# A change to a kernel

A Trainium2 kernel in Tile. Each change is traced through the code before it is run; then its result is given, and at the end why.

## The inputs

From the reference program:

~~~python
D_MODEL = 1024
BATCH = 1
SEQ = 512
DEPTH = 2
GRID_W = 64
CTX_LEN = 256
NORM_EPS = 1e-6
HEAD_DIM = 64
DIFF_HEADS = 4
DIFF_VDIM = 2 * HEAD_DIM
DIFF_WIDTH = DIFF_HEADS * DIFF_VDIM
DIFF_PROJ = 3 * DIFF_WIDTH
DIFF_SUBLN_EPS = 1e-5
Q_BLOCK = 128
ROPE_BASE = 10000.0
ROPE_AXIS_DIM = HEAD_DIM // 2
RWKV_HEADS = 8
RWKV_WIDTH = RWKV_HEADS * HEAD_DIM
DECAY_LORA = 64
ICLR_LORA = 64
GATE_LORA = 128
RWKV_PROJ = 3 * RWKV_WIDTH + DECAY_LORA + ICLR_LORA + GATE_LORA
RWKV_SPLITS = (RWKV_WIDTH, 2 * RWKV_WIDTH, 3 * RWKV_WIDTH, 3 * RWKV_WIDTH + DECAY_LORA, 3 * RWKV_WIDTH + DECAY_LORA + ICLR_LORA)
RWKV_GN_EPS = 64e-5
EVEN_PROJ = DIFF_PROJ + RWKV_PROJ
MIX_WIDTH = DIFF_WIDTH + RWKV_WIDTH
SSM_INNER = 2 * D_MODEL
SSM_HEAD_DIM = 64
SSM_HEADS = SSM_INNER // SSM_HEAD_DIM
SSM_GROUPS = 4
SSM_HEADS_PER_GROUP = SSM_HEADS // SSM_GROUPS
SSM_STATE = 128
SSM_CONV = 5
SSM_CHUNK = 128
SSM_CONV_CH = SSM_INNER + 2 * SSM_GROUPS * SSM_STATE
SSM_NORM_EPS = 1e-5
~~~

The reference program's inputs, by name, type and shape:

~~~text
x: float32 [1, 512, 1024]
c: float32 [1, 1024]
ctx: float32 [1, 256, 1024]
c_ctx: float32 [1024]
ada_w: float32 [2, 1024, 6144]
ada_b: float32 [2, 6144]
norm_mix: float32 [2, 1024]
norm_ffn: float32 [2, 1024]
ev_w_in: float32 [1, 1024, 3328]
ev_w_out: float32 [1, 1024, 1024]
diff_lambda: float32 [1, 4, 64]
diff_subln: float32 [1, 128]
rwkv_mu: float32 [1, 2, 1792]
rwkv_w0: float32 [1, 2, 512]
rwkv_w_up: float32 [1, 2, 64, 512]
rwkv_a0: float32 [1, 2, 512]
rwkv_a_up: float32 [1, 2, 64, 512]
rwkv_g_up: float32 [1, 128, 512]
rwkv_k_k: float32 [1, 512]
rwkv_k_a: float32 [1, 512]
rwkv_r_k: float32 [1, 8, 64]
rwkv_ln_w: float32 [1, 512]
rwkv_ln_b: float32 [1, 512]
ssm_w_in: float32 [1, 1024, 5184]
ssm_conv_w: float32 [1, 5, 3072]
ssm_conv_b: float32 [1, 3072]
ssm_dt_bias: float32 [1, 2, 32]
ssm_a_log: float32 [1, 2, 32]
ssm_d: float32 [1, 32]
ssm_norm_w: float32 [1, 2048]
ssm_w_out: float32 [1, 2048, 1024]
ffn_w_up: float32 [2, 1024, 5632]
ffn_conv_w: float32 [2, 3, 2816]
ffn_conv_b: float32 [2, 2816]
ffn_w_down: float32 [2, 2816, 1024]
final_norm: float32 [1024]
~~~

## The kernel

This version passes the check below. Parts that the changes do not touch are left out, as marked.

~~~python
import math
from contextlib import ExitStack
import numpy as np
import concourse.bass as bass
from concourse import mybir
F32 = mybir.dt.float32
F32R = mybir.dt.float32r
BF16 = mybir.dt.bfloat16
AF = mybir.ActivationFunctionType
ALU = mybir.AluOpType
AX = mybir.AxisListType
PSUM = bass.MemoryType.PSUM
DRAM = bass.MemoryType.DRAM
D = 1024
KD = 8
NCTX = 256
NLAT = 512
T = 768
# ... lines 19 to 21 left out
NH = 22
EPS = 1e-6
# ... lines 24 to 45 left out
def shape_constants():
# ... lines 47 to 58 left out
    tok = np.arange(NLAT)
# ... lines 60 to 65 left out
    put("rs", sign * np.sin(ang.astype(np.float64)))
    return c
def host_layout(inp):
# ... lines 69 to 75 left out
    for name, key in (
        ("ada_b", "ada_b"), ("norm_mix", "norm_mix"), ("norm_ffn", "norm_ffn"), ("final_norm", "final_norm"),
        ("mu", "rwkv_mu"), ("w0", "rwkv_w0"), ("a0", "rwkv_a0"), ("k_k", "rwkv_k_k"), ("k_a", "rwkv_k_a"),
# ... lines 79 to 88 left out
    cT = np.ascontiguousarray(np.stack([f["c"][0], f["c_ctx"]], axis=-1).reshape(KD, 128, 2).transpose(1, 0, 2))
    lora = np.concatenate([f["rwkv_w_up"][0], f["rwkv_a_up"][0]], axis=1).transpose(1, 0, 2)
    return {
        "xT": xT, "cT": cT, "par": par, "lamv": np.broadcast_to(f["diff_lambda"].reshape(1, 256), (128, 256)).copy(), "cst": shape_constants(),
        "ada_w": f["ada_w"], "ev_w_in": f["ev_w_in"][0], "ev_w_out": f["ev_w_out"][0],
        "lora": np.ascontiguousarray(lora), "g_up": f["rwkv_g_up"][0],
# ... lines 95 to 102 stand in the diff
    if dump is None:
        def dump(name, ap):
            return None
    def act(o, i, func, bias=0.0, scale=1.0, **kw):
        S.activation(out=o, in_=i, func=func, bias=bias, scale=scale, **kw)
    def tt(o, x, y, op):
        V.tensor_tensor(out=o, in0=x, in1=y, op=op)
    def ts(o, x, s1, op0, s2=None, op1=None):
        if op1 is None:
            V.tensor_scalar(out=o, in0=x, scalar1=s1, scalar2=None, op0=op0)
        else:
            V.tensor_scalar(out=o, in0=x, scalar1=s1, scalar2=s2, op0=op0, op1=op1)
    def stt(o, x, s, y, op0, op1):
        V.scalar_tensor_tensor(out=o, in0=x, scalar=s, in1=y, op0=op0, op1=op1)
    def split(hi, lo, src):
        act(hi, src, AF.Copy)
        tt(lo, src, hi.bitcast(F32), ALU.subtract)
    HALF = ((0, slice(0, 64), slice(64, 128)), (1, slice(64, 128), slice(0, 64)))
    MUL, ADD, SUB, MAX, MIN = ALU.mult, ALU.add, ALU.subtract, ALU.max, ALU.min
    with ExitStack() as es:
        cp = es.enter_context(tc.tile_pool(name="cp", bufs=1))
        wp = es.enter_context(tc.tile_pool(name="wp", bufs=2))
        pd = None
        wsp = None
        dr = es.enter_context(tc.tile_pool(name="dr", bufs=1, space=DRAM))
        par = cp.tile([128, NPAR], F32, name="par")
        cst = cp.tile([128, NCST - 1024], F32, name="cst")
        SY.dma_start(out=par, in_=a["par"])
        SY.dma_start(out=cst, in_=a["cst"][:, 0:NCST - 1024])
        def P(name, i=0, n=1):
            o, w = PCOLS[name]
            return par[:, o + i:o + i + n]
# ... lines 135 to 141 left out
        ones = small[:, 0:1]
        mod = cp.tile([128, 2, 48, 2], F32, name="mod")
        am = cp.tile([128, 2, 2, 8, 2], F32, name="am")
# ... lines 145 to 147 left out
        SY.dma_start(out=ct, in_=a["cT"])
        act(cs[:, :, 0:2], ct, AF.Silu)
        def wload(src, k, m):
            w = wsp.tile([128, 8, 128], F32, tag="ws", name="ws", bufs=3)
            SY.dma_start(out=w[:, 0:k, 0:m], in_=src.rearrange("(k p) m -> p k m", p=128))
            return w[:, 0:k, 0:m]
        def wsplit(src, k):
            w = wload(src, k, 128)
            hi = wsp.tile([128, 8, 128], F32R, tag="wh", name="wh")[:, 0:k, :]
            lo = wsp.tile([128, 8, 128], F32R, tag="wl", name="wl")[:, 0:k, :]
            split(hi, lo, w)
            return hi, lo
        def mm3(ps, whl, xhl, k0, nk, segs, first=True, last=True, xk0=0):
            wh, wl = whl
            xh, xl = xhl
            for k in range(nk):
                for j, (w, x) in enumerate(((wh, xh), (wh, xl), (wl, xh))):
                    for po, lo, hi in segs:
                        PE.matmul(ps[:, po:po + hi - lo], lhsT=w[:, k0 + k, :], rhs=x[:, xk0 + k, lo:hi],
                                  start=(first and k == 0 and j == 0), stop=(last and k == nk - 1 and j == 2))
        def mm3k(blocks, xhl, nk):
            xh, xl = xhl
            for k in range(nk) if isinstance(nk, int) else nk:
                for whl, dsts in blocks:
                    for j, (w, x) in enumerate(((whl[0], xh), (whl[0], xl), (whl[1], xh))):
                        for o, lo, hi in dsts:
                            PE.matmul(o, lhsT=w[:, k, :], rhs=x[:, k, lo:hi], start=(k == 0 and j == 0),
                                      stop=(k == KD - 1 and j == 2))
        DSEG = ((256, 0, NCTX), (512, NCTX, T))
        LSEG = ((512, 0, NLAT),)
        LSEG_OFF = ((512, NCTX, T),)
        def dense_ps():
            return pd.tile([128, 1024], F32, tag="d", name="dps")
        def ada_out(ps, layer, b0):
# ... lines 182 to 184 left out
            tt(mod[:, layer, b0:b0 + 4, :],
               ps[:, 128:256].rearrange("p (g c) -> p g c", g=4)[:, :, 0:2],
               P("ada_b", layer * 48 + b0, 4).unsqueeze(2).to_broadcast([128, 4, 2]), ADD)
        def ada(layer, blocks, psf, pool):
            for b0 in blocks:
                ps = psf()
                src = a["ada_w"][layer][:, b0 * 128:(b0 + 4) * 128].rearrange("(k p) m -> p k m", p=128)
                for k0 in range(0, KD, 2):
                    w = pool.tile([128, 2, 512], F32, tag="aws", name="aws", bufs=8)
                    SY.dma_start(out=w, in_=src[:, k0:k0 + 2, :])
                    for k in range(2):
                        for g in range(4):
                            PE.matmul(ps[32 * g:32 * g + 32, 0:128], lhsT=cs[:, k0 + k, :], rhs=w[:, k, g * 128:(g + 1) * 128],
                                      start=(k0 + k == 0), stop=(k0 + k == KD - 1))
                ada_out(ps, layer, b0)
        def prep_am(layer, which, pname, k0=0, n=8):
            b0 = 8 + 24 * which + k0
            stt(am[:, layer, which, k0:k0 + n], mod[:, layer, b0:b0 + n, :], 1.0,
                P(pname, layer * 8 + k0, n).unsqueeze(2).to_broadcast([128, n, 2]), ADD, MUL)
        def rsqrt_small(v, n, pool=None):
# ... lines 205 to 210 left out
            ts(t, t, -0.5, MUL, 1.5, ADD)
            tt(r, r, t, MUL)
            return r
        def bcast_rows(ps, off, r, nt):
            for i in range(nt):
                PE.matmul(ps[:, off + i * 128:off + (i + 1) * 128], lhsT=r[:, i:i + 1].to_broadcast([128, 128]),
                          rhs=ident, start=True, stop=True)
        def bcast_heads(ps, off, r, nt):
            for i in range(nt):
                for e in range(2):
                    PE.matmul(ps[64 * e:64 * e + 64, off + i * 128:off + (i + 1) * 128],
                              lhsT=r[:, 2 * i + e:2 * i + e + 1].to_broadcast([128, 64]), rhs=ident, start=True, stop=True)
        def norm_rows(x, sqf, n, nk, col, scale, eps, ps=None, pool=None):
            nt = n // 128
            if ps is None:
                ps = dense_ps()
            for k in range(nk):
                sq = sqf(k)
                act(sq, x(k), AF.Square)
                for i in range(nt):
                    PE.matmul(ps[:, 16 * i:16 * i + 1], lhsT=sq[:, i * 128:(i + 1) * 128], rhs=col,
                              start=(k == 0 and i == 0), stop=(k == nk - 1 and i == nt - 1))
            v = (pool or wp).tile([128, 48], F32, tag="rsv", name="rsv", bufs=2)[:, 0:nt]
            ts(v, ps[:, 0:16 * nt].rearrange("p (i c) -> p i c", c=16)[:, :, 0], scale, MUL, eps, ADD)
            r = rsqrt_small(v, nt, pool)
# ... lines 236 to 273 stand in the diff
        gd = dr.tile([128, 4, T], F32, name="gd")
        rwd = dr.tile([128, 4, T], F32, name="rwd")
        ePO, PO = ExitStack(), []
        def outw(m, k0):
            src = a["ev_w_out"][k0 * 128:(k0 + 4) * 128, m * 128:(m + 1) * 128]
            w = PO[0].tile([128, 4, 128], F32, tag="ow", name="ow", bufs=2)
            SY.dma_start(out=w, in_=src.rearrange("(k p) m -> p k m", p=128))
            hi = PO[0].tile([128, 4, 128], F32R, tag="oh", name="oh", bufs=2)
            lo = PO[0].tile([128, 4, 128], F32R, tag="ol", name="ol", bufs=2)
            split(hi, lo, w)
            return hi, lo
        with ExitStack() as e0:
            pr0 = e0.enter_context(tc.tile_pool(name="pr0", bufs=1))
            wa = pr0.tile([128, 2, T], F32, name="wa")
            G.memset(wa, 0.0)
            lora = pr0.tile([128, 2, 512], F32, name="lora")
            with ExitStack() as e1:
                pd = e1.enter_context(tc.tile_pool(name="pd", bufs=2, space=PSUM))
                wsp = e1.enter_context(tc.tile_pool(name="wsp", bufs=2))
                p0 = e1.enter_context(tc.tile_pool(name="p0", bufs=1))
                pp = e1.enter_context(tc.tile_pool(name="pp", bufs=2, space=PSUM))
                hh = p0.tile([128, KD, T], F32R, name="hh")
# ... lines 296 to 313 stand in the diff
                    SY.dma_start(out=lora, in_=a["lora"])
                    first_ps = [dense_ps(), dense_ps()]
                    mm3k([(w, [(ps[:, po:po + hi - lo], lo, hi) for po, lo, hi in DSEG]) for w, ps in zip(first_w, first_ps)],
                         (hh, hl), KD)
                    first_ps = dict(zip((8, 4), first_ps))
                dump("mod0", mod[:, 0, 0:16, :])
                dump("h0", hh.bitcast(F32))
                dump("h0l", hl.bitcast(F32))
                if stop == "h0":
                    return
                hs = (hh, hl)
                p0 = e1.enter_context(tc.tile_pool(name="p0b", bufs=1))
                rot = p0.tile([128, 1024], F32, name="rot")
                SY.dma_start(out=rot, in_=a["cst"][:, NCST - 1024:NCST])
# ... lines 328 to 330 left out
                SY.dma_start(out=lsrc[:, 0:256], in_=a["lamv"])
# ... lines 332 to 336 left out
                tt(lam[:, 4:5], lam[:, 3:4], lam[:, 2:3], SUB)
                lam_init = 0.8 - 0.6 * math.exp(0.0)
                ts(lam[:, 5:6], lam[:, 4:5], -lam_init, ADD)
                nlam = lam[:, 5:6]
                subw = p0.tile([128, 1], F32, name="subw")
                ts(subw, P("subln"), 1.0 - lam_init, MUL)
                def proj0(m, base):
                    if base == 0 and m in first_ps:
                        return first_ps.pop(m)
                    ps = dense_ps()
                    w = wsplit(a["ev_w_in"][:, base + m * 128:base + (m + 1) * 128], KD)
                    mm3(ps, w, hs, 0, KD, DSEG)
                    return ps
                def rope(ps, nm):
                    o = p0.tile([128, T], F32, tag=nm, name=nm, bufs=2)
                    act(o[:, 0:NCTX], ps[:, 256:512], AF.Copy)
                    sh = p0.tile([128, NLAT], F32, tag="rsh", name="rsh", bufs=1)
                    V.stream_shuffle(sh, ps[:, 512:1024], [(i + 16) % 32 for i in range(32)])
                    tt(o[:, NCTX:T], ps[:, 512:1024], rot[:, 0:512], MUL)
                    tt(sh, sh, rot[:, 512:1024], MUL)
                    tt(o[:, NCTX:T], o[:, NCTX:T], sh, ADD)
                    return o
                def tr_evac(src_cols, hi, lo):
                    n = len(src_cols)
                    ps = pp.tile([128, 512], F32, tag="t", name="tps", bufs=1)
# ... lines 362 to 380 left out
                def softmax_units(qs, ks, q0, nq, nk, vbase, aTh, aTl):
# ... lines 382 to 385 left out
                    for m, own, oth in HALF:
                        off = m * nk
# ... lines 388 to 408 left out
                def attention(h, qs, ks, vT):
# ... lines 410 to 414 left out
                    for q0, nqt, nk, o0 in ((0, 2, 256, 0), (256, 4, T, 256)):
# ... lines 416 to 419 left out
                        po = pp.tile([128, 512], F32, tag="t", name="tps", bufs=1)
# ... lines 421 to 426 left out
                    rs = norm_rows(lambda k: ot, lambda k: p0.tile([128, T], F32, tag="sqa", name="sqa", bufs=1),
                                   T, 1, ones, 1.0 / 128, 1e-5, ps=pp.tile([128, 1536], F32, tag="s", name="s", bufs=1)[:, 0:1024])
# ... lines 429 to 456 left out
                for j in (4, 5, 6, 7, 0, 1, 2, 3, 8, 9, 10, 11):
# ... lines 458 to 464 left out
                    if j == 7:
                        ps = pp.tile([128, 1536], F32, tag="s", name="s", bufs=1)
                        for m, kr in enumerate(krs):
                            sq = p0.tile([128, T], F32, tag="sqa", name="sqa", bufs=1)
# ... lines 469 to 495 left out
            with ExitStack() as e2:
                pw = e2.enter_context(tc.tile_pool(name="pw", bufs=1))
# ... lines 498 to 500 left out
                ZB, EB, AB, CA = 12, 1, 3, 10
# ... lines 502 to 537 left out
                first = {}
# ... lines 539 to 624 left out
                def invert(mt):
# ... lines 626 to 644 left out
                    for st_ in range(2):
                        for u2 in range(2):
# ... lines 647 to 657 left out
                            for i in range(2):
                                dst, src = (dt_[B1[i], us, :], mp[B1[i]]) if st_ == 0 else (mt[B0[i], us, 32:64], mp[B0[i]])
# ... lines 660 to 766 left out
                def finish(tq, q, n_):
                    xps = (gps, fps)[n_ % 2]
                    y = yts[tq // 256 * 256][:, :, tq % 256:tq % 256 + 128]
                    yc = xps()
                    for m in range(4):
                        PE.matmul(yc[:, m, :], lhsT=cen, rhs=y[:, m, :], start=True, stop=True)
                    sq = pw.tile([128, 4, 128], F32, tag="kb", name="sq", bufs=ZB)
                    act(sq, yc, AF.Square)
                    tt(y, yc, q[:, :, 1, :], MUL)
                    ps = xps()
                    for m in range(4):
                        PE.matmul(ps[:, 0, 2 * m:2 * m + 2], lhsT=sq[:, m, :], rhs=bd[:, ::64], start=(m == 0), stop=(m == 3))
                    v = wp.tile([128, 48], F32, tag="rsv", name="rsv", bufs=2)[:, 0:8]
                    ts(v, ps[:, 0, 0:8], 1.0 / 64, MUL, 64e-5, ADD)
                    r = rsqrt_small(v, 8)
                    ps = xps()
                    bcast_heads(ps.rearrange("p m t -> p (m t)"), 0, r, 4)
                    tt(y, y, ps, MUL)
                    tt(y, y, q[:, :, 0, :], ADD)
                    SY.dma_start(out=rwd[:, :, tq:tq + 128], in_=y)
# ... lines 787 to 804 left out
                def ada_gen():
                    loads = [(layer, b0, k0) for layer, lo in ((0, 16), (1, 0)) for b0 in range(lo, 48, 4) for k0 in range(0, KD, 2)]
                    ws = {}
                    def load(i):
                        if i < len(loads):
                            layer, b0, k0 = loads[i]
                            src = a["ada_w"][layer][:, b0 * 128:(b0 + 4) * 128].rearrange("(k p) m -> p k m", p=128)
# ... lines 812 to 831 left out
                def att_part(ath, atl, m):
                    wh, wl = outw(m, 0)
# ... lines 834 to 848 left out
                for gi in range(3):
# ... lines 850 to 859 left out
                    for c in range(4):
# ... lines 861 to 868 left out
                        if gi == 2:
                            done = {0: (0, 128), 1: (), 2: (512, 384), 3: (640, 256)}[c]
                            for tq in done:
                                finish(tq, finish_pre(tq), tq // 128)
# ... lines 873 to 875 left out
                        if gi == 1 and c == 3:
# ... lines 877 to 880 left out
                            po = ePO.enter_context(tc.tile_pool(name="po", bufs=1, side="right"))
                            PO.append(po)
                            ath = po.tile([128, 4, T], F32R, name="ath")
                            atl = po.tile([128, 4, T], F32R, name="atl")
                            for k in range(4):
                                f = po.tile([128, T], F32, tag="xp", name="xp", bufs=2)
                                SY.dma_start(out=f, in_=attd[:, k, :])
                                split(ath[:, k, :], atl[:, k, :], f)
                        if gi == 2:
                            att_part(ath, atl, 2 * c)
                            att_part(ath, atl, 2 * c + 1)
                    cks, mt = nxt, nmt
                if stop == "rwkv":
                    dump("rw", rwd)
                    dump("mod", mod)
                    return
# ... lines 897 to 921 stand in the diff
                    cw = [P("ffn_cw", layer * 66 + i * 22 + j) for i in range(3)]
                    act(t, ps[:, off:1024], AF.Identity, bias=P("ffn_cb", layer * 22 + j), scale=cw[1])
                    for c, lo, hi in segs:
                        stt(t[:, lo + 1:hi], ps[:, off + lo:off + hi - 1], cw[0], t[:, lo + 1:hi], MUL, ADD)
                        stt(t[:, lo:hi - 1], ps[:, off + lo + 1:off + hi], cw[2], t[:, lo:hi - 1], MUL, ADD)
# ... lines 927 to 945 stand in the diff
            split(dst[0][:, k, :], dst[1][:, k, :], f)
# ... lines 947 to 953 stand in the diff
                mix = (pm.tile([128, 4, T], F32R, name="mh"), pm.tile([128, 4, T], F32R, name="ml"))
                for k in range(4):
# ... lines 956 to 978 stand in the diff
            pxl = es.enter_context(tc.tile_pool(name="pxl", bufs=1, side="right"))
            xl = pxl.tile([128, KD, NLAT], F32, name="xl")
            for m in range(KD):
                G.tensor_copy(out=xl[:, m, :], in_=x[:, m, NCTX:T])
            with ExitStack() as e:
                pd = e.enter_context(tc.tile_pool(name="pd3", bufs=2, space=PSUM))
                ps_ = e.enter_context(tc.tile_pool(name="ps3", bufs=4, space=PSUM))
                wsp = e.enter_context(tc.tile_pool(name="wsp3", bufs=2, side="right"))
                ph = e.enter_context(tc.tile_pool(name="ph", bufs=1, side="right"))
                h1 = (ph.tile([128, KD, T], F32R, name="h1h"), ph.tile([128, KD, T], F32R, name="h1l"))
                ch = ph.tile([128, NLAT], F32R, name="ch")
                eh = ph.tile([128, NLAT], F32R, name="eh")
# ... lines 991 to 997 left out
                for d, nm in ((0, "triu"), (1, "tril")):
                    ts(mneg[:, d], C(nm), 2.0 ** 100, MUL, -2.0 ** 100, ADD)
# ... lines 1000 to 1002 left out
                ts(cwh, P("conv_w", 0, 120), 0.5, MUL)
                ts(cbh, P("conv_b", 0, 24), 0.5, MUL)
                pa = e.enter_context(tc.tile_pool(name="pa", bufs=1, side="right"))
                WIN = a["ssm_w_in"]
                def sps():
                    return ps_.tile([128, 512], F32, tag="s", name="sps")
                def wsplit_g(w):
                    hi = wsp.tile([128, 8, 128], F32R, tag="wh", name="wh", bufs=2)
                    lo = wsp.tile([128, 8, 128], F32R, tag="wl", name="wl", bufs=2)
# ... lines 1012 to 1014 left out
                    G.tensor_tensor(out=lo, in0=w, in1=hi.bitcast(F32), op=SUB)
                    return hi, lo
                def wload_g(src, k, m):
                    w = wsp.tile([128, 8, 128], F32, tag="ws", name="ws", bufs=2)
                    w = w.rearrange("p k m -> p (k m)")[:, 0:k * m].rearrange("p (k m) -> p k m", m=m)
                    SY.dma_start(out=w, in_=src.rearrange("(k p) m -> p k m", p=128))
                    return w
                XS = ((256, 0, NCTX), (512, NCTX, T))
                def conv_silu(ps, segs, ci, cv, o):
                    for off, n in segs:
                        o_ = 0 if off == segs[0][0] else segs[0][1]
                        v = cv[:, o_:o_ + n]
                        act(v, ps[:, off:off + n], AF.Identity, bias=cbh[:, ci:ci + 1], scale=cwh[:, 48 + ci:49 + ci])
                        for i in (0, 1, 3, 4):
                            s_ = i - 2
                            a0, a1 = max(0, -s_), n - max(0, s_)
                            stt(v[:, a0:a1], ps[:, off + a0 + s_:off + a1 + s_], cwh[:, i * 24 + ci:i * 24 + ci + 1], v[:, a0:a1], MUL, ADD)
                    act(o, cv, AF.Tanh)
                    stt(o, o, 1.0, cv, ADD, MUL)
                XF, SZ, BF, CF, GY, GN = {}, {}, {}, {}, {}, {}
                def cv_tile():
                    return pa.tile([128, T], F32, tag="cv", name="cv", bufs=1)
                def item_x(j):
# ... lines 1038 to 1040 left out
                    return dict(src=WIN[:, 2048 + j * 128:2176 + j * 128], k=KD, m=128, evac=evac, dst="dense", seg=XS)
                def item_b(g):
# ... lines 1043 to 1045 left out
                    return dict(src=WIN[:, 4096 + g * 128:4224 + g * 128], k=KD, m=128, evac=evac, dst="dense", seg=XS)
                def item_c(g):
                    def evac(ps):
                        CF[g] = pa.tile([128, NLAT], F32, tag="cf", name="cf", bufs=2)
                        conv_silu(ps, ((512, 512),), 20 + g, cv_tile()[:, 0:NLAT], CF[g])
                    return dict(src=WIN[:, 4608 + g * 128:4736 + g * 128], k=KD, m=128, evac=evac, dst="dense", seg=((512, NCTX, T),))
                def item_z(j):
                    def evac(ps):
                        SZ[j] = pa.tile([128, NLAT], F32, tag="sz", name="sz", bufs=2)
                        act(SZ[j], ps[:, 512:1024], AF.Tanh, scale=0.5)
                        stt(SZ[j], SZ[j], 1.0, ps[:, 512:1024], ADD, MUL)
                    return dict(src=WIN[:, j * 128:(j + 1) * 128], k=KD, m=128, evac=evac, dst="dense", seg=((512, NCTX, T),))
                def item_o(g, m0):
# ... lines 1059 to 1068 stand in the diff
                        gh, gl = GN[it["out"]]
                        for k in range(4):
                            for j, (w, x) in enumerate(((wh, gh), (wh, gl), (wl, gh))):
                                PE.matmul(ps[:, 512 * h:512 * h + 512], lhsT=w[:, k, h * 128:(h + 1) * 128], rhs=x[k],
                                          start=(k == 0 and j == 0), stop=(k == 3 and j == 2))
                        return
                    xh, xlo = h1
                    for k in range(4 * h, 4 * h + 4):
                        for j, (w, x) in enumerate(((wh, xh), (wh, xlo), (wl, xh))):
                            for po, lo, hi in it["seg"]:
                                PE.matmul(ps[:, po:po + hi - lo], lhsT=w[:, k, :], rhs=x[:, k, lo:hi],
                                          start=(k == 0 and j == 0), stop=(k == KD - 1 and j == 2))
                def load_item(it):
                    if it is not None and "raw" not in it and "w" not in it:
                        it["raw"] = wload_g(it["src"], it["k"], it["m"])
                def split_item(it):
                    if it is not None and "w" not in it:
                        load_item(it)
                        it["w"] = wsplit_g(it["raw"])
                def dense_stream(items):
                    prev = None
                    for n, it in enumerate(items):
                        nxt = items[n + 1] if n + 1 < len(items) else None
                        nx2 = items[n + 2] if n + 2 < len(items) else None
                        split_item(it)
                        load_item(nxt)
                        ps = dense_ps()
                        mm_half(it, ps, 0)
                        if prev is not None:
                            prev[0]["evac"](prev[1])
                        yield
                        split_item(nxt)
                        load_item(nx2)
                        mm_half(it, ps, 1)
                        prev = (it, ps)
                        yield
                    prev[0]["evac"](prev[1])
                def dt_chain(pt, psd):
                    n = T // 2
                    def tl(nm):
                        return pt.tile([128, n], F32, name=nm)
# ... lines 1110 to 1114 left out
                    act(na, P("a_log"), AF.Exp)
                    ts(na, na, -1.0, MUL)
# ... lines 1117 to 1194 left out
                def scan(u):
# ... lines 1196 to 1265 left out
                    def ex_act(h, pss):
                        exs = []
                        for d in range(2):
                            ix = d * 32 + h0 + h
                            x_ = pb.tile([128, 512], F32, tag="ex", name="ex", bufs=2)
# ... lines 1271 to 1275 left out
                    def m_of(exs):
                        m_ = pb.tile([128, 512], F32, tag="m_", name="m_", bufs=3)
# ... lines 1278 to 1332 left out
                    m0 = m_of(x0)
# ... lines 1334 to 1342 left out
                    d0 = yd_mm(0, (m0, m1))
# ... lines 1344 to 1357 left out
                    if jj == 1:
                        psn = sps()
                        for x4 in range(4):
                            sq = pb.tile([128, 512], F32, tag="t%d" % (x4 % 2), name="t")
                            act(sq, GY[4 * g + x4], AF.Square)
                            for i in range(4):
                                PE.matmul(psn[:, 16 * i:16 * i + 1], lhsT=sq[:, i * 128:(i + 1) * 128], rhs=ones,
# ... lines 1365 to 1367 left out
                        ts(v, psn[:, 0:64].rearrange("p (i c) -> p i c", c=16)[:, :, 0], 1.0 / 512, MUL, 1e-5, ADD)
                        r_ = rsqrt_small(v, 4)
                        psb = sps()
                        bcast_rows(psb, 0, r_, 4)
                        yield
                        his, los = [], []
                        for x4 in range(4):
                            j = 4 * g + x4
                            gv = GY[j]
                            gl = pb.tile([128, 512], F32R, tag="gl", name="gl", bufs=4)
                            gh = pb.tile([128, 512], F32R, tag="gh", name="gh", bufs=4)
                            stt(gv, gv, P("norm_w", j), psb, MUL, MUL)
                            act(gh, gv, AF.Copy)
                            tt(gl, gv, gh.bitcast(F32), SUB)
# ... lines 1382 to 1388 stand in the diff
                with tc.tile_pool(name="pn", bufs=1, side="right") as pn:
                    wdt = pn.tile([128, 8, 192], F32, name="wdt")
                    wd = [pn.tile([128, 8, 192], F32R, name="wd%d" % i) for i in range(2)]
                    G.memset(wdt[:, :, 0:64], 0.0)
# ... lines 1393 to 1409 stand in the diff
                    g, jj = divmod(u, 2)
                    its = []
                    if u > 0:
                        its += [item_z(2 * u), item_z(2 * u + 1)]
                    if u < 7:
# ... lines 1415 to 1417 left out
                    if g > 0 and jj == 0 and g < 3:
                        its += [item_o(g - 1, m0) for m0 in range(0, KD, 2)]
                    if u == 7:
                        its += [item_o(2, m0) for m0 in range(0, KD, 2)]
                    units.append(its)
                counts = [2 * len(its) for its in units]
                dg_ = dense_stream(pre + [it for its in units for it in its])
                with tc.tile_pool(name="pt", bufs=1) as pt:
                    dtg = dt_chain(pt, psd)
                    next(dtg)
                    first_items[0]["evac"](psx[0])
                    next(dtg)
                    first_items[1]["evac"](psx[1])
# ... lines 1431 to 1438 left out
                    for _ in range(3):
                        next(dg_)
                pb_ = e.enter_context(tc.tile_pool(name="pb", bufs=1, side="right"))
                PT["pb"] = pb_
                for u in range(8):
# ... lines 1444 to 1451 left out
                            done += 1
                        if i < n - 1:
                            next(dg_, None)
                    for _ in sg_:
                        pass
# ... lines 1457 to 1466 stand in the diff
            dump("xa1", xl)
        with ExitStack() as e:
# ... lines 1469 to 1488 stand in the diff
    import concourse.tile as _tile
    from concourse.bass_utils import run_bass_kernel_spmd as _run
    arrays = {f"in_{k}": v for k, v in host_layout(inputs).items()}
    nc = _bacc.Bacc("TRN2", target_bir_lowering=False, num_devices=1)
    aps = {k[3:]: nc.dram_tensor(k, v.shape, mybir.dt.from_np(v.dtype), kind="ExternalInput").ap() for k, v in arrays.items()}
# ... lines 1494 to 1498 left out
    return np.ascontiguousarray(o.transpose(2, 1, 0)).reshape(1, NLAT, D)
~~~

## The check

Each version is built for the chip and then run in the instruction-level simulator with its race detector on. The run must end, and the outputs must be finite and agree with the reference within bounds. A version can fail by a data race, a semaphore race, a deadlock, NaN or inf, wrong values, a read of memory that it has not written, or a refusal by the build. The simulator fills memory that was never written with NaN and refuses most reads of bytes that still belong to an earlier tile. Tile gives a tile its slot at its first write; tiles of one tag take their slots in the order in which the code first writes them, while other ready work may be reordered; a deadlock over slots is found when the kernel is built.

## Change 1, to the kernel above

~~~diff
--- before.py
+++ after.py
@@ -95,8 +95,9 @@
         "ssm_w_in": f["ssm_w_in"][0], "ssm_w_out": f["ssm_w_out"][0],
         "ffn_w_up": f["ffn_w_up"], "ffn_w_down": f["ffn_w_down"],
     }
-SEG_ALL = ((1, 0, NCTX), (0, NCTX, T))
+SEG_ALL = ((0, NCTX, T), (1, 0, NCTX))
 SEG_LAT = ((0, 0, NLAT),)
+SEG_HALF = ((0, 0, 256), (0, 256, 512))
 def build(tc, a, out, dump=None, stop=None):
     nc = tc.nc
     V, S, G, PE, SY = nc.vector, nc.scalar, nc.gpsimd, nc.tensor, nc.sync
@@ -236,38 +237,37 @@
             bcast_rows(ps, 1024 - n, r, nt)
             return ps[:, 1024 - n:1024]
         class SqSum:
-            def __init__(self, pool, n):
-                self.pool, self.n, self.k = pool, n, 0
-                self.acc = pool.tile([128, n], F32, tag="nacc", name="nacc", bufs=1)
+            def __init__(self, pool, lo, hi, nm=""):
+                self.pool, self.lo, self.hi, self.nm, self.first = pool, lo, hi, nm, True
+                self.acc = pool.tile([128, hi - lo], F32, tag="nacc" + nm, name="nacc", bufs=1)
             def add(self, xk):
-                if self.k == 0:
+                xk = xk[:, self.lo:self.hi]
+                if self.first:
                     act(self.acc, xk, AF.Square)
                 else:
-                    sq = self.pool.tile([128, self.n], F32, tag="nsq", name="nsq", bufs=2)
+                    sq = self.pool.tile([128, self.hi - self.lo], F32, tag="nsq" + self.nm, name="nsq", bufs=2)
                     act(sq, xk, AF.Square)
                     tt(self.acc, self.acc, sq, ADD)
-                self.k += 1
-            def finish(self, ps=None):
-                nt = self.n // 128
-                if ps is None:
-                    ps = dense_ps()
+                self.first = False
+            def finish(self, ps, off):
+                nt = (self.hi - self.lo) // 128
+                c0 = 16 * (self.lo // 128)
                 for i in range(nt):
-                    PE.matmul(ps[:, 16 * i:16 * i + 1], lhsT=self.acc[:, i * 128:(i + 1) * 128], rhs=ones,
+                    PE.matmul(ps[:, c0 + 16 * i:c0 + 16 * i + 1], lhsT=self.acc[:, i * 128:(i + 1) * 128], rhs=ones,
                               start=(i == 0), stop=(i == nt - 1))
                 v = wp.tile([128, 48], F32, tag="rsv", name="rsv", bufs=2)[:, 0:nt]
-                ts(v, ps[:, 0:16 * nt].rearrange("p (i c) -> p i c", c=16)[:, :, 0], 1.0 / D, MUL, EPS, ADD)
+                ts(v, ps[:, c0:c0 + 16 * nt].rearrange("p (i c) -> p i c", c=16)[:, :, 0], 1.0 / D, MUL, EPS, ADD)
                 r = rsqrt_small(v, nt)
-                bcast_rows(ps, 1024 - self.n, r, nt)
-                return ps[:, 1024 - self.n:1024]
-        def modulate(pool, x, h, rs, layer, which, segs, n, ks=range(KD)):
+                bcast_rows(ps, off + self.lo, r, nt)
+        def modulate(pool, x, h, rs, layer, which, segs, ks=range(KD)):
             hh, hl = h
             for k in ks:
-                u = pool.tile([128, n], F32, tag="nu", name="nu", bufs=2)
                 for c, lo, hi in segs:
+                    u = pool.tile([128, 512], F32, tag="nu", name="nu", bufs=3)[:, 0:hi - lo]
                     b = mod[:, layer, 24 * which + k, c:c + 1]
-                    stt(u[:, lo:hi], x[:, k, lo:hi], am[:, layer, which, k, c:c + 1], rs[:, lo:hi], MUL, MUL)
-                    act(hh[:, k, lo:hi], u[:, lo:hi], AF.Identity, bias=b)
-                    stt(hl[:, k, lo:hi], u[:, lo:hi], b, hh[:, k, lo:hi].bitcast(F32), ADD, SUB)
+                    stt(u, x[:, k, lo:hi], am[:, layer, which, k, c:c + 1], rs[:, lo:hi], MUL, MUL)
+                    act(hh[:, k, lo:hi], u, AF.Identity, bias=b)
+                    stt(hl[:, k, lo:hi], u, b, hh[:, k, lo:hi].bitcast(F32), ADD, SUB)
         projd = dr.tile([4, 128, 4, T], F32, name="projd")
         attd = dr.tile([128, 4, T], F32, name="attd")
         xd = dr.tile([128, KD, T], F32, name="xd")
@@ -296,18 +296,20 @@
                 hl = p0.tile([128, KD, T], F32R, name="hl")
                 with tc.tile_pool(name="px", bufs=1) as px:
                     x = px.tile([128, KD, T], F32, name="x")
-                    nsq = SqSum(px, T)
+                    nsq = SqSum(px, 0, T)
                     for k in range(KD):
                         SY.dma_start(out=x[:, k, :], in_=a["xT"][:, k, :])
                         nsq.add(x[:, k, :])
-                    rs = nsq.finish(pp.tile([128, 1536], F32, tag="s", name="s", bufs=1)[:, 0:1024])
+                    rs = pp.tile([128, 1536], F32, tag="s", name="s", bufs=1)
+                    nsq.finish(rs, 256)
+                    rs = rs[:, 256:1024]
                     def t_ps():
                         return pp.tile([128, 512], F32, tag="t", name="tps", bufs=1)
                     first_w = []
                     for k0 in (0, 4):
                         ada(0, (k0, 8 + k0), t_ps, px)
                         prep_am(0, 0, "norm_mix", k0, 4)
-                        modulate(px, x, (hh, hl), rs, 0, 0, SEG_ALL, T, range(k0, k0 + 4))
+                        modulate(px, x, (hh, hl), rs, 0, 0, SEG_ALL, range(k0, k0 + 4))
                         if k0 == 0:
                             for m in (8, 4):
                                 first_w.append(wsplit(a["ev_w_in"][:, m * 128:(m + 1) * 128], KD))
@@ -897,25 +899,37 @@
         def residual(x, ps, layer, gidx, m, segs, off):
             for c, lo, hi in segs:
                 stt(x[:, m, lo:hi], ps[:, off + lo:off + hi], mod[:, layer, gidx * 8 + m, c:c + 1], x[:, m, lo:hi], MUL, ADD)
-        def ffn(layer, x, nsq, segs, n, msegs, pool, after):
+        def norm_start(pool, norms, x, hs, layer, which, off, segs, blocks):
+            ps = dense_ps()
+            for sn, seg in zip(norms, segs):
+                sn.finish(ps, off)
+                modulate(pool, x, hs, ps[:, off:1024], layer, which, (seg,))
+                for k in range(KD):
+                    for f in blocks:
+                        f(k, seg[1], seg[2])
+        def dense_block(whl, hs, ps, off):
+            def f(k, lo, hi):
+                for j, (w, x) in enumerate(((whl[0], hs[0]), (whl[0], hs[1]), (whl[1], hs[0]))):
+                    PE.matmul(ps[:, off + lo:off + hi], lhsT=w[:, k, :], rhs=x[:, k, lo:hi],
+                              start=(k == 0 and j == 0), stop=(k == KD - 1 and j == 2))
+            return f
+        def ffn(layer, x, norms, segs, nsegs, n, msegs, pool, after):
             off = 1024 - n
             hs = (pool.tile([128, KD, n], F32R, name="fhh"), pool.tile([128, KD, n], F32R, name="fhl"))
             up = a["ffn_w_up"][layer]
             dn = a["ffn_w_down"][layer]
             def upw(col):
                 return wsplit(up[:, col * 128:(col + 1) * 128], KD)
-            def dests(ps):
-                return [(ps[:, po:po + hi - lo], lo, hi) for po, lo, hi in msegs]
             def up1(col):
                 ps = dense_ps()
-                mm3k([(upw(col), dests(ps))], hs, KD)
+                mm3(ps, upw(col), hs, 0, KD, msegs)
                 return ps
             w0, w1 = upw(NH), upw(0)
-            modulate(pool, x, hs, nsq.finish(), layer, 1, segs, n)
             ps0, ps1 = dense_ps(), dense_ps()
-            mm3k([(w0, dests(ps0)), (w1, dests(ps1))], hs, KD)
+            norm_start(pool, norms, x, hs, layer, 1, off, nsegs, [dense_block(w0, hs, ps0, off), dense_block(w1, hs, ps1, off)])
             for j0, j1 in ((0, 8), (8, 16), (16, 22)):
                 acts = []
+                nk = j1 - j0
                 for j in range(j0, j1):
                     ps = up1(NH + j) if j else ps0
                     t = pool.tile([128, n], F32, tag="fg", name="fg", bufs=2)
@@ -927,19 +941,40 @@
                     act(t, t, AF.Silu)
                     ps = up1(j) if j else ps1
                     tt(t, t, ps[:, off:1024], MUL)
-                    ah = pool.tile([128, n], F32R, tag="ah", name="ah", bufs=12)
-                    al = pool.tile([128, n], F32R, tag="al", name="al", bufs=12)
+                    ah = pool.tile([128, T], F32R, tag="ah", name="ah", bufs=12)[:, 0:n]
+                    al = pool.tile([128, T], F32R, tag="al", name="al", bufs=12)[:, 0:n]
                     split(ah, al, t)
                     acts.append((ah, al))
+                def down(ps, whl, lo, hi):
+                    for k, (ah, al) in enumerate(acts):
+                        for j, (w, x_) in enumerate(((whl[0], ah), (whl[0], al), (whl[1], ah))):
+                            PE.matmul(ps[:, off + lo:off + hi], lhsT=w[:, k, :], rhs=x_[:, lo:hi],
+                                      start=(k == 0 and j == 0), stop=(k == nk - 1 and j == 2))
+                held = []
                 for m in range(KD):
-                    ps = dense_ps()
-                    wh, wl = wsplit(dn[j0 * 128:j1 * 128, m * 128:(m + 1) * 128], j1 - j0)
-                    for k, (ah, al) in enumerate(acts):
-                        mm3(ps, (wh[:, k:k + 1], wl[:, k:k + 1]), (ah.unsqueeze(1), al.unsqueeze(1)), 0, 1, msegs,
-                            first=(k == 0), last=(k == j1 - j0 - 1))
-                    residual(x, ps, layer, 5, m, segs, off)
-                    if j1 == NH:
-                        after(m)
+                    src = dn[j0 * 128:j1 * 128, m * 128:(m + 1) * 128]
+                    if j1 < NH:
+                        ps = dense_ps()
+                        mm3d = wsplit(src, nk)
+                        for k, (ah, al) in enumerate(acts):
+                            mm3(ps, (mm3d[0][:, k:k + 1], mm3d[1][:, k:k + 1]), (ah.unsqueeze(1), al.unsqueeze(1)), 0, 1, msegs,
+                                first=(k == 0), last=(k == nk - 1))
+                        residual(x, ps, layer, 5, m, segs, off)
+                        continue
+                    w = wload(src, nk, 128)
+                    whl = [pool.tile([128, T], F32R, tag=tg, name="wd", bufs=12).rearrange("p (k m) -> p k m", m=128) for tg in ("ah", "al")]
+                    split(whl[0], whl[1], w)
+                    held.append((m, whl))
+                    todo = [(m, whl, nsegs[0])]
+                    if m < 4:
+                        todo.append((m, whl, nsegs[1]))
+                    if m == KD - 1:
+                        todo += [(m_, w_, nsegs[1]) for m_, w_ in held[4:]]
+                    for m_, w_, seg in todo:
+                        ps = dense_ps()
+                        down(ps, w_, seg[1], seg[2])
+                        residual(x, ps, layer, 5, m_, (seg,), off)
+                        after(m_, nsegs.index(seg))
         def load_split(pool, dst, k, src, n):
             f = pool.tile([128, n], F32, tag="lsp", name="lsp", bufs=3)
             SY.dma_start(out=f, in_=src)
@@ -947,7 +982,7 @@
         with ExitStack() as e3:
             pxr = e3.enter_context(tc.tile_pool(name="pxr", bufs=1))
             x = pxr.tile([128, KD, T], F32, name="x0")
-            nsq = SqSum(pxr, T)
+            nsq = [SqSum(pxr, lo, hi, "ab"[i]) for i, (c, lo, hi) in enumerate(SEG_ALL)]
             with ExitStack() as e:
                 pd = e.enter_context(tc.tile_pool(name="pd1", bufs=3, space=PSUM))
                 pm = e.enter_context(tc.tile_pool(name="pm", bufs=1))
@@ -956,23 +991,33 @@
                     load_split(pm, mix, k, rwd[:, k, :], T)
                 for m in range(KD):
                     SY.dma_start(out=x[:, m, :], in_=xd[:, m, :])
+                held = []
                 for m in range(KD):
-                    ps = dense_ps()
-                    mm3(ps, outw(m, 4), mix, 0, 4, DSEG)
-                    residual(x, ps, 0, 2, m, SEG_ALL, 256)
-                    nsq.add(x[:, m, :])
+                    whl = outw(m, 4)
+                    held.append((m, whl))
+                    todo = [(m, whl, 0)]
+                    if m < 4:
+                        todo.append((m, whl, 1))
+                    if m == KD - 1:
+                        todo += [(m_, w_, 1) for m_, w_ in held[4:]]
+                    for m_, w_, si in todo:
+                        c, lo, hi = SEG_ALL[si]
+                        ps = dense_ps()
+                        mm3(ps, w_, mix, 0, 4, ((256 + lo, lo, hi),))
+                        residual(x, ps, 0, 2, m_, (SEG_ALL[si],), 256)
+                        nsq[si].add(x[:, m_, :])
             ePO.close()
             dump("xa0", x)
             nsq1 = []
-            def after0(m):
-                if m == 0:
-                    nsq1.append(SqSum(pxr, T))
-                nsq1[0].add(x[:, m, :])
+            def after0(m, si):
+                if not nsq1:
+                    nsq1.extend(SqSum(pxr, lo, hi, "ab"[i]) for i, (c, lo, hi) in enumerate(SEG_ALL))
+                nsq1[si].add(x[:, m, :])
             with ExitStack() as e:
                 pd = e.enter_context(tc.tile_pool(name="pd2", bufs=4, space=PSUM))
                 wsp = e.enter_context(tc.tile_pool(name="wsp2", bufs=2))
                 pf = e.enter_context(tc.tile_pool(name="pf", bufs=1))
-                ffn(0, x, nsq, SEG_ALL, T, DSEG, pf, after0)
+                ffn(0, x, nsq, SEG_ALL, SEG_ALL, T, DSEG, pf, after0)
             dump("xb0", x)
             if stop == "l0":
                 return
@@ -1059,10 +1104,7 @@
                     def evac(ps):
                         for i in range(2):
                             residual(xl, ps, 1, 2, m0 + i, SEG_LAT, 512 * i)
-                        after1(m0)
                     return dict(src=a["ssm_w_out"][g * 512:(g + 1) * 512, m0 * 128:(m0 + 2) * 128], k=4, m=256, evac=evac, out=g)
-                def after1(m0):
-                    return None
                 def mm_half(it, ps, h):
                     wh, wl = it["w"]
                     if "out" in it:
@@ -1382,7 +1424,6 @@
                             his.append(gh)
                             los.append(gl)
                         GN[g] = (his, los)
-                rs = nsq1[0].finish()
                 first_items = [item_x(0), item_x(1)]
                 for it in first_items:
                     split_item(it)
@@ -1393,17 +1434,17 @@
                     G.memset(wdt[:, :, 128:192], 0.0)
                     SY.dma_start(out=wdt[:, :, 64:128], in_=WIN[:, SSM_IN - 64:SSM_IN].rearrange("(k p) m -> p k m", p=128))
                     split(wd[0], wd[1], wdt)
-                    modulate(pn, x, h1, rs, 1, 0, SEG_ALL, T)
                     psd = sps()
                     psx = [dense_ps(), dense_ps()]
+                    blocks = [dense_block(it["w"], h1, ps, 256) for it, ps in zip(first_items, psx)]
+                    norm_start(pn, nsq1, x, h1, 1, 0, 256, SEG_ALL, blocks)
                     for k in range(KD):
                         for j, (wi, xi) in enumerate(((0, 0), (0, 1), (1, 0))):
                             for hf in range(2):
                                 PE.matmul(psd[:, 0:384], lhsT=wd[wi][:, k, 64 - 64 * hf:192 - 64 * hf], rhs=h1[xi][:, k, 384 * hf:384 * hf + 384],
                                           start=(k == 0 and j == 0 and hf == 0), stop=(k == KD - 1 and j == 2 and hf == 1))
-                        for it, ps in zip(first_items, psx):
-                            mm3k([(it["w"], [(ps[:, po:po + hi - lo], lo, hi) for po, lo, hi in XS])], h1, (k,))
                 e3.close()
+                pnq = es.enter_context(tc.tile_pool(name="pnq", bufs=1))
                 pre = [item_z(0), item_z(1), item_b(0), item_c(0)]
                 units = []
                 for u in range(8):
@@ -1457,10 +1498,24 @@
                 for _ in dg_:
                     pass
                 dump("gyl", xl)
-                nsq2 = []
+                nsq2 = [SqSum(pnq, lo, hi, "ab"[i]) for i, (c, lo, hi) in enumerate(SEG_HALF)]
+                def o_part(it, m0, si):
+                    wh, wl = it["w"]
+                    gh, gl = GN[3]
+                    ps = dense_ps()
+                    lo, hi = (0, NLAT) if si is None else SEG_HALF[si][1:]
+                    for i in range(2):
+                        for k in range(4):
+                            for j, (w, x_) in enumerate(((wh, gh), (wh, gl), (wl, gh))):
+                                PE.matmul(ps[:, 512 * i + lo:512 * i + hi], lhsT=w[:, k, i * 128:(i + 1) * 128], rhs=x_[k][:, lo:hi],
+                                          start=(k == 0 and j == 0), stop=(k == 3 and j == 2))
+                        for sj in ((0, 1) if si is None else (si,)):
+                            residual(xl, ps, 1, 2, m0 + i, (SEG_HALF[sj],), 512 * i)
+                            nsq2[sj].add(xl[:, m0 + i, :])
                 tail_items = [item_o(3, m0) for m0 in range(0, KD, 2)]
-                for _ in dense_stream(tail_items):
-                    pass
+                for it, m0, si in ((0, 0, None), (1, 2, None), (2, 4, 0), (3, 6, 0), (2, 4, 1), (3, 6, 1)):
+                    split_item(tail_items[it])
+                    o_part(tail_items[it], m0, si)
             if stop == "mamba":
                 dump("xa1", xl)
                 return
@@ -1469,20 +1524,20 @@
             pd = e.enter_context(tc.tile_pool(name="pd5", bufs=4, space=PSUM))
             wsp = e.enter_context(tc.tile_pool(name="wsp5", bufs=2))
             pf = e.enter_context(tc.tile_pool(name="pf1", bufs=1))
-            nsq = SqSum(pf, NLAT)
-            for m in range(KD):
-                nsq.add(xl[:, m, :])
             nsq3 = []
-            def after3(m):
-                if m == 0:
-                    nsq3.append(SqSum(pf, NLAT))
-                nsq3[0].add(xl[:, m, :])
-            ffn(1, xl, nsq, SEG_LAT, NLAT, LSEG, pf, after3)
-            rs = nsq3[0].finish()
-            for k in range(KD):
-                o = pf.tile([128, NLAT], F32, tag="nu", name="nu", bufs=2)
-                stt(o, xl[:, k, :], P("final_norm", k), rs, MUL, MUL)
-                SY.dma_start(out=out[:, k, :], in_=o)
+            def after3(m, si):
+                if not nsq3:
+                    nsq3.extend(SqSum(pnq, lo, hi, "ab"[i]) for i, (c, lo, hi) in enumerate(SEG_HALF))
+                nsq3[si].add(xl[:, m, :])
+            ffn(1, xl, nsq2, SEG_LAT, SEG_HALF, NLAT, LSEG, pf, after3)
+            ps = dense_ps()
+            for si, (c, lo, hi) in enumerate(SEG_HALF):
+                nsq3[si].finish(ps, 512)
+                for k in range(0, KD, 2):
+                    o = pf.tile([128, 2, 256], F32, tag="nu", name="nu", bufs=3)
+                    for i in range(2):
+                        stt(o[:, i, :], xl[:, k + i, lo:hi], P("final_norm", k + i), ps[:, 512 + lo:512 + hi], MUL, MUL)
+                    SY.dma_start(out=out[:, k:k + 2, lo:hi], in_=o)
 _OUT = (128, KD, NLAT)
 def kernel(**inputs):
     import concourse.bacc as _bacc
~~~

### Trace

1. Hunks in order.
 - `SEG_ALL` is reversed and `SEG_HALF` added.
 - `SqSum` takes a range and a tag suffix, and `finish(ps, off)` writes into a given tile. `modulate` uses tag `nu` at 512 columns, bufs=3.
 - In the first layer, `finish(rs, 256)` runs on tag `s`.
 - `norm_start` and `dense_block` are new. `ffn` interleaves norm and matmuls by segment.
 - `ah`/`al` become T wide and also carry the last block's down weights. `held` delays segment 1.
 - The mix projection gets its own `held` list over `outw`.
 - `after0` goes per segment. The Mamba start uses `norm_start`, and pool `pnq` is new.
 - `o_part` replaces the tail stream. The final norm runs by halves.

2. Segment order. `residual` and `modulate` unpack `(c, lo, hi)`, so c still travels with its range. In `SqSum.finish`, segment (0,256,768) gives c0=32, nt=4: sums in columns 32..95, broadcast to 512..1023. Segment (1,0,256) gives c0=0, nt=2: sums in 0..31, broadcast to 256..511. Does a `start` damage a live sum? It clears bits, not data, over a 2 KiB bank. Only the first sum matmul of a group has `start`, and the others land on clear bits and overwrite. For the first layer lo=0, nt=6: sums in 0..95, broadcast from 256 to 1023, and `rs[:, 256:1024]` reads exactly that.

3. `dense_block` with off=256 writes 512..1023 (bank 1), then 256..511 (bank 0). With off=512 the halves 512..767 and 768..1023 share a bank. Are two groups open there at once? `norm_start` runs all k of one segment before the next, and each block has its own `ps`, so the first half is finished when the second `start` clears bits. The values stay.

4. `modulate`: `u` is at most 512 wide and is indexed without lo, while `x`, `rs` and `hh` are indexed with lo:hi. `rs=ps[:, off:1024]` has origin off, the same as `off + self.lo` in the broadcast. `stt` takes one PSUM operand, `rs`; its scalar is an SBUF column. Legal for VectorE.

5. `ffn` slots. Tag `d` in `pd2` has 4 bufs; the norm tile, `ps0` and `ps1` make 3. `w0` and `w1` take both `wh` slots, and the next `upw` comes after their reads. The `nu` tag was 2×3072 bytes and is now 3×2048, also 6144. The accumulators are 2048+1024 plus 2×(2048+1024) = 9216, against 3072+6144 before. No growth.

6. Down weights in `ah`/`al`, 12 slots. The last block has nk=6, and `[128,T]` rearranges to 6×128 = 768, which fits. Six activations stay live. m=0..3 use both segments at once and free their slots. m=4..7 stay held: 6+4 = 10 of 12. Slots come from a free pool, so they need not be taken in strict rotation. This fits.

7. Mix projection, the other `held` list. The loop runs `whl = outw(m, 4)`, and `outw` is untouched: `hi = PO[0].tile(... tag="oh", name="oh", bufs=2)` and the same for `ol`. By hand:
 - m=0: split, segment 0, segment 1. The slot is free after its last matmul. m=1, 2, 3 are alike.
 - m=4: `todo = [(4, whl, 0)]`. Segment 1 is left for `held[4:]`, so the `oh` and `ol` slots stay taken.
 - m=5: likewise. Both slots of `oh` and both of `ol` are now taken.
 - m=6: `split(hi, lo, w)` must write a third live tile of `oh`. It needs the release of m=4 or m=5, which depends on their segment 1 matmuls, written after m=7.

8. Can those late matmuls be moved earlier? Their operands are ready: `mix` and the weights of m=4. Their destination is `ps = dense_ps()`, tag `d`, bufs=3. In code order the `d` tiles run (4,0), (5,0), (6,0), (7,0), (4,1), (5,1), and so on. Tiles of one tag are first written in that order, so the tile of (4,1) cannot be started before that of (6,0). The tile of (6,0) is first written by a matmul that reads the `oh` tile of m=6. The cycle is closed: `oh` for m=6 waits for the (4,1) matmuls, these wait behind the (6,0) tile, and that waits for `oh` of m=6. A third `d` buffer does not help, since the order blocks and not the count.

9. Does another release break it? `ow` is only read by `split`. The `att_part` weights, `outw(m,0)`, share these tags but come earlier in the code and only ever release slots. `ePO.close()` follows the loop. Nothing printed raises the two slots, so the finding stands and does not depend on engine timing.

10. Mamba start: `pd3` has bufs=2, but the norm tile and two `psx` are live. First writes come in the order norm, `psx[0]`, `psx[1]`. `psx[1]` waits for the norm tile's release, which needs segment 1's `finish` and `modulate`. Those write no new `d` tile and need nothing from `psx[1]`, so as ready work they may be moved ahead. This one is tight, but it has a way out, unlike step 8.

11. `o_part`: items 2 and 3 hold the two `wh` slots between visits, and no fifth item is split in between. Each `ps` half or bank completes one group before the next starts. `GN[3]` comes from the finished scan. Pool `pnq` adds 2048 + 4096 = 6144 bytes; the total there cannot be formed from the printed lines. In the final norm each `nu` tile is 2×256 floats, 2048 bytes, and all its halves are written before the DMA.

12. Weighing: PSUM groups, indices and operands hold up in the printed lines. The pressure on `pd3` and the space for `pnq` are lesser doubts. The certain fault is four held weight pairs in tags `oh`/`ol` of two slots, with the tag order of `d` closing the cycle. The forecast is a deadlock over slots, found when the kernel is built, at the output projection of layer 0 for m=6.

Verdict before the run: it deadlocks (chance of passing: 5 in 100).

### Result

The version deadlocked.

~~~text
DeadlockException: Deadlock detected!
Tile oh_8748 (needed by I-8750, InstActivation from kernel.py::108) is waiting for a slot of tag 'oh' (without tag= or offset=, a tile's tag is its name) of pool 'po' (bufs=2); all of that tag's slots are held by oh_8702, oh_8725.
If the tiles on a line above must be live at the same time, raise bufs= for their tag or give some of them another tag.
  line 1550, in kernel: with _tile.TileContext(nc) as tc:
~~~

## Trying a fix

Steps 7 and 8 found this: `oh_8748`, for m=6, needs a slot of tag `oh` in `po`, and `oh_8702` and `oh_8725`, for m=4 and m=5, hold both. This repair gives `oh` and `ol` four slots each; `pm` adds them outside the scan's lifetime.

~~~diff
--- before.py
+++ after.py
@@ -275,10 +275,10 @@
         rwd = dr.tile([128, 4, T], F32, name="rwd")
         ePO, PO = ExitStack(), []
-        def outw(m, k0):
+        def outw(m, k0, pool=None, nb=2):
             src = a["ev_w_out"][k0 * 128:(k0 + 4) * 128, m * 128:(m + 1) * 128]
             w = PO[0].tile([128, 4, 128], F32, tag="ow", name="ow", bufs=2)
             SY.dma_start(out=w, in_=src.rearrange("(k p) m -> p k m", p=128))
-            hi = PO[0].tile([128, 4, 128], F32R, tag="oh", name="oh", bufs=2)
-            lo = PO[0].tile([128, 4, 128], F32R, tag="ol", name="ol", bufs=2)
+            hi = (pool or PO[0]).tile([128, 4, 128], F32R, tag="oh", name="oh", bufs=nb)
+            lo = (pool or PO[0]).tile([128, 4, 128], F32R, tag="ol", name="ol", bufs=nb)
             split(hi, lo, w)
             return hi, lo
@@ -994,5 +994,5 @@
                 held = []
                 for m in range(KD):
-                    whl = outw(m, 4)
+                    whl = outw(m, 4, pm, 4)
                     held.append((m, whl))
                     todo = [(m, whl, 0)]
~~~

The pairs of m=0 to 3 finish both segments before (4,0), so four slots serve m=4 to 7 and the cycle opens. `pm` grows to 24576 + 9216 + 16384 = 50176 bytes; with 43008 in `po` that is 93184, below the 122880 that `pf` needs for `fhh`, `fhl`, `ah` and `al` beside the same `pxr`. Hidden risks remain: three `d` tiles over two slots in `pd3`, and 6144 bytes for `pnq`. Passing is more likely than not. Chance of passing: 73 in 100.

The patched version passed the check.

The pass confirms that four slots each of `oh` and `ol` in `pm` open the cycle, and that both forecast risks, the `d` tiles in `pd3` and the space for `pnq`, did not stop this version; nothing ran on a chip. The patch cures the fault for the check. It keeps the whole change and adds no ordering; its price is 16384 bytes in `pm`, while in the printed lines the two slots each of `oh` and `ol` in `po` serve only `att_part`. The four slots are needed only because the loop keeps its order; running segment 1 of the held pairs before m=6 loads its weights would be another way to open the cycle.

## Why change 1 failed

The rule that decides the case comes from the check's description: tiles of one tag are first written in code order. A weight pair whose last matmuls write a later `d` tile therefore cannot be released ahead of a trip that itself waits for a weight slot.

In the original kernel `mm3(ps, outw(m, 4), mix, 0, 4, DSEG)` used both segments in one trip, so two slots were enough.

On a chip. The build stops while the instructions are being ordered, so no program exists and nothing reaches a chip.

The trace in hindsight. Steps 7 and 8 decided it, and both hold: the held pairs fill the tags, and the code order of `d` closes the loop.

Step 5 leaves out layer 1, where its "No growth" does not hold: `nu` grows from 2×2048 = 4096 to 3×2048 = 6144 bytes, and `ah` and `al` grow from 2048 to 3072 bytes in each of 24 tiles.

The failing run left open step 10's way out. The patched version touches neither `pd3` nor `pnq` and passes, so for this build the slots of `pd3` bring no deadlock and `pnq` fits.

To carry over. When a loop is changed to keep weights for a later pass, count the tiles still held at its last trip against `bufs` of every tag that the loading helper uses. Then check whether the releasing matmuls write a tile that comes, in the code order of its tag, after a tile that the blocked trip must write first.
